# A change to a kernel

A Trainium2 kernel in Tile for eight cores. Each change is traced through the code before it is run; then its result is given, and at the end why.

## The inputs

From the reference program:

~~~python
D_MODEL = 2048
BATCH = 1
SEQ = 256
DEPTH = 1
CHUNK = 64
EPS = 1e-6
NEG_INF = -1e30
GMLP_BLOCK = 128
GMLP_GROUPS = 8
GMLP_WIDTH = 1024
GMLP_GROUP_DIM = GMLP_WIDTH // GMLP_GROUPS
ATT_HEADS = 16
ATT_HEAD_DIM = 64
ATT_WIDTH = ATT_HEADS * ATT_HEAD_DIM
LEFT_CHUNKS = 8
BAND = LEFT_CHUNKS + 1
MAX_REL = 256
N_BRANCH = 2
IN_COLS = 2 * GMLP_WIDTH + 3 * ATT_WIDTH + N_BRANCH * D_MODEL
N_GROUPS = 4
EXPERTS_PER_GROUP = 8
TOP_K = 2
D_EXPERT = 512
N_MOD = 6
kernel_name = 'hybrid_gmlp_bandattn_hmoe_adaln'
_drawn_inputs = setup_float32
def setup_float32(seed: int = 0) -> dict:
    key = jax.random.key(0)
    ks = jax.random.split(key, 24)
    f32 = jnp.float32
    L, D = DEPTH, D_MODEL
    def nrm(k, shape, scale):
        return jax.random.normal(k, shape, f32) * scale
    return {
        'x': nrm(ks[0], (BATCH, SEQ, D), 1.0),
        'c': nrm(ks[1], (BATCH, D), 1.0),
        'ada_w': nrm(ks[2], (L, D, N_MOD * D), 0.5 * D ** -0.5),
        'ada_b': nrm(ks[3], (L, N_MOD * D), 0.02),
        'norm1_g': 1.0 + nrm(ks[4], (L, D), 0.1),
        'w_in': nrm(ks[5], (L, D, IN_COLS), D ** -0.5),
        'gmlp_ln_g': 1.0 + nrm(ks[6], (L, GMLP_WIDTH), 0.1),
        'gmlp_ln_b': nrm(ks[7], (L, GMLP_WIDTH), 0.02),
        'gmlp_w_s': nrm(ks[8], (L, GMLP_GROUPS, GMLP_BLOCK, GMLP_BLOCK), GMLP_BLOCK ** -0.5),
        'gmlp_b_s': 1.0 + nrm(ks[9], (L, GMLP_GROUPS, GMLP_BLOCK), 0.1),
        'rel_bias': nrm(ks[10], (L, ATT_HEADS, 2 * MAX_REL + 1), 0.5),
        'w_branch_a': nrm(ks[11], (L, GMLP_WIDTH, D), GMLP_WIDTH ** -0.5),
        'w_branch_b': nrm(ks[12], (L, ATT_WIDTH, D), ATT_WIDTH ** -0.5),
        'w_out': nrm(ks[13], (L, D, D), D ** -0.5),
        'norm2_g': 1.0 + nrm(ks[14], (L, D), 0.1),
        'w_group': nrm(ks[15], (L, D, N_GROUPS), D ** -0.5),
        'w_expert': nrm(ks[16], (L, N_GROUPS, D, EXPERTS_PER_GROUP), D ** -0.5),
        'w1': nrm(ks[17], (L, N_GROUPS, EXPERTS_PER_GROUP, D, D_EXPERT), D ** -0.5),
        'w3': nrm(ks[18], (L, N_GROUPS, EXPERTS_PER_GROUP, D, D_EXPERT), D ** -0.5),
        'w2': nrm(ks[19], (L, N_GROUPS, EXPERTS_PER_GROUP, D_EXPERT, D), D_EXPERT ** -0.5),
        'final_g': 1.0 + nrm(ks[20], (D,), 0.1),
    }
def setup_float32(seed=0):
    import zlib
    import numpy as np
    out = dict(_drawn_inputs(seed))
    spreads = {}
    factors = {'ada_b': 2.756,
     'gmlp_ln_g': 4.019,
     'gmlp_ln_b': 30.306,
     'gmlp_b_s': 4.245,
     'rel_bias': 3.328}
    for name, (base, spread) in spreads.items():
        noise = np.random.default_rng([zlib.crc32(name.encode()), seed]).standard_normal(out[name].shape)
        drawn = base * np.exp(spread * noise) if base else spread * noise
        out[name] = jnp.asarray(drawn.astype(out[name].dtype))
    for name, factor in factors.items():
        out[name] = (out[name] * factor).astype(out[name].dtype)
    return out
def setup_inputs():
    return {k: jnp.asarray(v).astype(jnp.bfloat16) for k, v in setup_float32(0).items()}
~~~

## The kernel

This version passes the check below. Parts that the changes do not touch are left out, as marked.

~~~python
import contextlib
import concourse.bass as bass
from concourse import mybir
from concourse.masks import make_identity
from concourse.replica_groups import CoreAddress, get_dma_mask_from_physical, logical_to_physical_core_id
G = [list(range(8))]
F32 = mybir.dt.float32
BF = mybir.dt.bfloat16
ALU = mybir.AluOpType
AF = mybir.ActivationFunctionType
AX = mybir.AxisListType
EPS = 1e-6
DEPTH = 3
BUFS = 24
CAP = 128
WIN = 80
NEG = -1e30
def input_shard_spec():
    ax = ("core_a", "core_b", "hbm")
    pair = ("core_a", "core_b")
    return {
        "x": (None, "hbm", None),
        "norm2_g": (None, ax),
        "gmlp_ln_g": (None, pair),
        "gmlp_ln_b": (None, pair),
# ... lines 26 to 38 left out
class Stream:
    def __init__(self, tc, pool, bufs):
        self.tc, self.nc, self.pool, self.bufs = tc, tc.nc, pool, bufs
        self.srcs, self.tiles, self.used, self.gone, self.dmas = [], [], 0, set(), []
    def load(self, dst, src, depth=DEPTH):
        d = self.nc.sync.dma_start(out=dst, in_=src)
        if len(self.dmas) >= depth:
            self.tc.add_manual_dep(d.ins, self.dmas[-depth].ins.name, mybir.DependencyInfo(mybir.DependencyClass.Sync, mybir.DependencyReason.DATA), reason="queue depth")
        self.dmas.append(d)
    def add(self, shape, src, cut=1):
        self.srcs.append((shape, src, cut))
        return len(self.srcs) - 1
    def pump(self):
        while len(self.tiles) < len(self.srcs) and len(self.tiles) < self.used + self.bufs:
            shape, src, cut = self.srcs[len(self.tiles)]
            t = self.pool.tile(shape, BF, name=f"w{len(self.tiles)}", tag="w")
            n = shape[1] // cut
            for i in range(cut):
                if len(shape) == 4 and i:
                    for k in (0, 2):
                        self.load(t[:, i, k:k + 2], src[:, i, k:k + 2], DEPTH + 2)
                elif len(shape) == 4:
                    self.load(t[:, i], src[:, i], DEPTH + 1)
                else:
                    sl = slice(i * n, (i + 1) * n)
                    self.load(t[:, sl], src[:, sl])
            self.tiles.append(t)
    def get(self, i):
        assert i < len(self.tiles), (i, len(self.tiles))
        return self.tiles[i]
    def done(self, i):
        self.gone.add(i)
        while self.used in self.gone:
            self.used += 1
        self.pump()
def kernel(tc, ins, outs):
    nc = tc.nc
    out = outs[0]
    pid = nc.sync.partition_id()
    pv = nc.vector.partition_id()
    V, A, P_, GP = nc.vector, nc.scalar, nc.tensor, nc.gpsimd
    ET = mybir.EngineType
    with contextlib.ExitStack() as st:
        wpool = st.enter_context(tc.tile_pool(name="w", bufs=BUFS))
        sb = st.enter_context(tc.tile_pool(name="sb", bufs=1))
        ps = st.enter_context(tc.tile_pool(name="ps", bufs=8, space=bass.MemoryType.PSUM))
        st.enter_context(tc.manual_schedule(engines={ET.SP, ET.PE, ET.DVE, ET.Activation}))
        def T(shape, dt=F32, name=None, bufs=1, tag=None):
            return sb.tile(shape, dt, name=name, tag=tag or name, bufs=bufs)
        def PS(shape, dt=F32, name="p"):
            return ps.tile(shape, dt, name=name, tag="ps")
        def xchg(dst, src, name, rearrange=None):
            with tc.collective(replica_groups=G, shared_outs=[dst], sems=1, stream=name) as cc:
                (recv,) = cc.sems
                kw = {"rearrange": "R p S f -> S p R f"} if rearrange else {"repeat": "R p f -> S p R f"}
                cc.remote_dma_broadcast_einops(dst, src, remote_sem=recv, **kw)
                cc.wait_inc(recv, 16, acquire=[dst])
        PIECES = [range(i, i + 2) for i in (2, 0, 4, 6)]
        def spread(dst, src, name):
            with tc.collective(replica_groups=G, shared_outs=[dst[:]], sems=4, stream=name) as cc:
                sems = cc.sems
                for arm in tc.SwitchCoreId([ET.Pool], n=128):
                    me = arm.logical % 8
                    phys = [logical_to_physical_core_id(arm.logical - me + i, arm.node_id_4) for i in range(8)]
                    for recv, slots in zip(sems, PIECES):
                        taken, moves = 0, []
                        for i in slots:
                            r = (me // 2 ^ (3, 2, 1, 0)[i // 2]) * 2 + i % 2
                            reach = get_dma_mask_from_physical(phys[me], phys[r]) & ~taken
                            n = 4 if slots[0] < 4 else 8
                            free = [e for e in range(16) if reach >> e & 1][:n]
                            assert len(free) == n
                            mask = sum(1 << e for e in free)
                            taken |= mask
                            a = CoreAddress.from_physical(phys[r])
                            moves.append(bass.RemoteDMATransfer(dma_engine_mask=mask, srcs=[src[:, i]],
                                                                dsts=[bass.Dst(dst[:, r ^ me], rid=a.rid, pnc=a.pnc, write_sem=recv.sem)]))
                        cc.remote_dma_fused(moves)
                for recv, q, n in zip(sems, (4, 6, 2, 0), (8, 8, 16, 16)):
                    cc.wait_inc(recv, n, acquire=[dst[:, q:q + 2]])
        def swap(dst, src, name):
            with tc.collective(replica_groups=G, shared_outs=[dst], sems=1, stream=name) as cc:
                (recv,) = cc.sems
                for arm in tc.SwitchCoreId([ET.Pool], n=128):
                    me = arm.logical % 8
                    here, there = (logical_to_physical_core_id(arm.logical - me + i, arm.node_id_4) for i in (me, me ^ 1))
                    a = CoreAddress.from_physical(there)
                    mask = get_dma_mask_from_physical(here, there)
                    assert mask == 0xffff
                    cc.remote_dma_fused([bass.RemoteDMATransfer(dma_engine_mask=mask, srcs=[src], dsts=[bass.Dst(dst, rid=a.rid, pnc=a.pnc, write_sem=recv.sem)])])
                cc.wait_inc(recv, 16, acquire=[dst])
        def blocks(p):
            b = p // 2
            b1 = p // 4 * 2 + (b + 1) % 2
            return [(b1 + 2) % 4, (b + 2) % 4, b1, b]
        ws = Stream(tc, wpool, BUFS)
        x, ada, win = ins["x"], ins["ada_w"], ins["w_in"]
        xt = T([128, 2, 2048], BF, "xt", tag="b8", bufs=3)
        ws.load(xt[:, 0, :], x[0])
        def adat(part):
            c = bass.ds(pid * 256 + part * 2048, 256)
            return [ws.add([128, 8, 256], ada[0, h * 1024:(h + 1) * 1024, c].rearrange("(k p) f -> p k f", p=128)) for h in range(2)]
        odd = pid % 2
        def wcol(base, step):
            c = bass.ds((pid // 2) * 256 + base + odd * step, 256)
            return [ws.add([128, 8, 256], win[0, h * 1024:(h + 1) * 1024, c].rearrange("(k p) f -> p k f", p=128)) for h in range(2)]
        adaA = [adat(i) for i in range(2)]
        wv, wq, wk = wcol(1024, 3072), wcol(0, 2048), wcol(3072, 0)
        wgt = [ws.add([128, 8, 256], win[0, h * 1024:(h + 1) * 1024, bass.ds(pid * 256 + b, 256)].rearrange("(k p) f -> p k f", p=128))
               for b in (5120, 7168) for h in range(2)]
        wa = ws.add([128, 8, 256], ins["w_branch_a"][0].rearrange("(k p) f -> p k f", p=128))
        wb = ws.add([128, 8, 256], ins["w_branch_b"][0].rearrange("(k p) f -> p k f", p=128))
        wo = [ws.add([128, 8, 256], ins["w_out"][0, h * 1024:(h + 1) * 1024, :].rearrange("(k p) f -> p k f", p=128)) for h in range(2)]
        adaB = [adat(i) for i in range(2, 5)]
        adaC = [adat(5)]
        W1, W3, W2 = {}, {}, {}
        pblk = blocks(pid)
        def expert(d, name, g):
            if name != "w2":
                d[g] = [ws.add([128, 4, 512], ins[name][0, g, 0, h * 512:(h + 1) * 512, :].rearrange("(k p) f -> p k f", p=128)) for h in range(4)]
            else:
                d[g] = []
                for j in range(4):
                    cols = ins[name][0, g, 0, :, bass.ds(pblk[j] * 512, 512)]
                    if g == 3 and j == 3:
                        d[g].append(ws.add([128, 2, 4, 256], cols.rearrange("(k p) (c f) -> p c k f", p=128, c=2), 2))
                    else:
                        d[g].append(ws.add([128, 4, 512], cols.rearrange("(k p) f -> p k f", p=128), 2 if g == 3 and j == 2 else 1))
        for g in range(4):
            expert(W1, "w1", g)
            if g:
                expert(W2, "w2", g - 1)
            expert(W3, "w3", g)
        expert(W2, "w2", 3)
        ws.pump()
        rows = T([116, 128], BF, "rows")
        crow = T([16, 128], BF, "crow")
        A.dma_start(out=crow[:], in_=ins["c"][0].rearrange("(n f) -> n f", f=128))
        A.dma_start(out=rows[0:96, :], in_=ins["ada_b"][0].rearrange("(n f) -> n f", f=128))
        A.dma_start(out=rows[96:112, :], in_=ins["norm1_g"][0].rearrange("(n f) -> n f", f=128))
        A.dma_start(out=rows[112:114, :], in_=ins["norm2_g"][0].rearrange("(n f) -> n f", f=128))
        idf = T([128, 128], F32, "idf")
        make_identity(nc, idf[:])
        mhalf = T([128, 2], F32, "mhalf")
        GP.memset(mhalf[:], -0.5)
        one1 = T([128, 1], F32, "one1")
        V.memset(one1[:], 1.0)
        epsc = T([128, 1], F32, "epsc")
        V.memset(epsc[:], EPS)
        wsrc = T([128, 512], BF, "wsrc")
        V.memset(wsrc[:], 0.0)
        onesb = T([128, 128], BF, "onesb")
        V.memset(onesb[:], 1.0)
        eights = T([128, 128], BF, "eights")
        V.memset(eights[:], 640.0 / WIN)
        fives = T([128, 128], BF, "fives")
        V.memset(fives[:], 640.0 / CAP)
        onesf = T([128, 128], F32, "onesf")
        V.memset(onesf[:], 1.0)
        aT = [T([128, 4, 128], BF, f"aT{g}") for g in range(4)]
        for t in aT:
            V.memset(t[:], 0.0)
        S4 = T([64, 2, 4, 128], BF, "S4", tag="t2")
        V.memset(S4[:], 0.0)
        GP.affine_select(out=S4[:], in_=S4[:], compare_op=ALU.not_equal, fill=1.0, base=0, pattern=[[-128, 2], [1, 4], [-1, 128]], channel_multiplier=4)
        idb = T([128, 128], BF, "idb")
        V.tensor_copy(idb[:], idf[:])
        dum = T([128, 1], F32, "dum")
        A.activation(dum[:], one1[:], AF.Gelu)
        def rsqrt(dst, src):
            GP.tensor_tensor(out=dst, in0=src, in1=mhalf[:], op=ALU.pow)
        def warm(n):
            p = PS([128, 512], F32, "warm")
            for _ in range(n):
                P_.matmul(p[:], lhsT=wsrc[:, 0:128], rhs=wsrc[:], start=True, stop=True)
        pcT = PS([128, 16], BF, "pcT")
        P_.transpose(pcT[:], crow[:], idb[0:16, 0:16])
        th = T([128, 16], F32, "th")
        A.activation(th[:], pcT[:], AF.Tanh, scale=0.5)
        ch = T([128, 16], F32, "ch")
        V.tensor_scalar(ch[:], pcT[:], 0.5, None, op0=ALU.mult)
        cs = T([128, 16], BF, "cs")
        V.scalar_tensor_tensor(cs[:], in0=th[:], scalar=1.0, in1=ch[:], op0=ALU.add, op1=ALU.mult)
        rp = PS([128, 116], BF, "rp")
        P_.transpose(rp[:], rows[:], idb[0:116, 0:116])
        vecs = T([128, 116], F32, "vecs")
        V.tensor_copy(vecs[:, 0:114], rp[:, 0:114])
        abo = T([128, 6, 1, 2], F32, "abo")
        V.tensor_copy(abo[:], vecs[:, 0:96].rearrange("p (a s t) -> p a s t", a=6, s=8)[:, :, bass.ds(pv, 1), :])
        swap(xt[:, 1, :], xt[:, 0, :], "x")
        ss = T([128, 3], F32, "ss")
        scr = T([128, 2048], BF, "scr", tag="b4", bufs=4)
        scr1 = T([128, 1024], BF, "scr1", tag="b4", bufs=4)
        scr2 = T([128, 256], BF, "scr2")
        rin = T([128, 2], F32, "rin")
        rstd1 = T([128, 2], F32, "rstd1")
        xn = T([128, 2, 2048], BF, "xn", tag="b8", bufs=3)
        xo = T([128, 2, 256], BF, "xo")
        A.activation(scr[:], xt[:, 0, :], AF.Square, accum_out=ss[:, 0:1])
        A.activation(scr[:, 0:1024], xt[:, 1, 0:1024], AF.Square, accum_out=ss[:, 1:2])
        for tt in range(2):
            place = bass.ds(1 - pv % 2 if tt else pv % 2, 1)
            if tt:
                V.scalar_tensor_tensor(scr1[:], in0=xt[:, 1, 1024:], scalar=1.0, in1=xt[:, 1, 1024:], op0=ALU.mult, op1=ALU.mult, accum_out=ss[:, 2:3])
                V.tensor_tensor(out=ss[:, 1:2], in0=ss[:, 1:2], in1=ss[:, 2:3], op=ALU.add)
            V.tensor_scalar(rin[:, tt:tt + 1], ss[:, tt:tt + 1], 1.0 / 2048, EPS, op0=ALU.mult, op1=ALU.add)
            GP.tensor_tensor(out=rstd1[:, tt:tt + 1], in0=rin[:, tt:tt + 1], in1=mhalf[:, 0:1], op=ALU.pow)
            V.tensor_scalar(xn[:, place, :], xt[:, tt:tt + 1, :], rstd1[:, tt:tt + 1], None, op0=ALU.mult)
            V.tensor_copy(xo[:, place, :], xt[:, tt:tt + 1, bass.ds(pv * 256, 256)])
        def modulate(p, tiles, i, h):
            w = ws.get(tiles[i][h])
            for dt in range(2):
                for k in range(8):
                    P_.matmul(p[:, i, dt:dt + 1], lhsT=w[:, k, dt * 128:(dt + 1) * 128], rhs=cs[:, h * 8 + k:h * 8 + k + 1],
                              start=i == h == dt == k == 0, stop=i == len(tiles) - 1 and h == dt == 1 and k == 7)
            ws.done(tiles[i][h])
        def own(p, m0, name):
            n = p.shape[1]
            m = T([128, 2 * n], F32, name)
            V.tensor_tensor(out=m[:].rearrange("p (a t) -> p a t", t=2), in0=p[:], in1=abo[:, m0:m0 + n, 0, :], op=ALU.add)
            return m
        psA = PS([128, 2, 2], F32, "psA")
        hT0 = T([128, 16, 256], BF, "hT0", tag="b8", bufs=3)
        def xposes(q):
            tp = PS([128, 4, 256], BF, "tp")
            for j in range(4):
                for tt in range(2):
                    k = q * 4 + j
                    P_.transpose(tp[:, j, tt * 128:(tt + 1) * 128], xn[:, tt, k * 128:(k + 1) * 128], idb[:])
            if q % 2:
                A.copy(hT0[:, q * 4:q * 4 + 4, :], tp[:])
            else:
                V.tensor_copy(hT0[:, q * 4:q * 4 + 4, :], tp[:])
        modulate(psA, adaA, 0, 0)
        modulate(psA, adaA, 0, 1)
        modulate(psA, adaA, 1, 0)
        modulate(psA, adaA, 1, 1)
        mAs = own(psA, 0, "mAs")
        mAr = T([128, 8, 4], F32, "mAr")
        xchg(mAr[:], mAs[:], "modA")
        for q in range(4):
            xposes(q)
        wsp = T([64, 2, 2, 128], BF, "wsp")
        GP.dma_start(out=wsp[:], in_=ins["gmlp_w_s"][0].rearrange("g (p e) s -> p g e s", e=2))
        brow = T([1, 4, 256], BF, "brow")
        for i, src in enumerate((ins["gmlp_ln_g"][:, :], ins["gmlp_ln_b"][:, :], ins["gmlp_b_s"][0].rearrange("g t -> (g t)").unsqueeze(0), ins["final_g"][:].unsqueeze(0))):
            GP.dma_start(out=brow[:, i, :], in_=src)
        H = T([128, 4, 256], BF, "H", tag="s1")
        H32 = T([32, 4, 352], BF, "H32", tag="s5")
        rb = ins["rel_bias"][0, 0:4, :]
        GP.dma_start(out=H32[:], in_=bass.AP(rb.tensor, rb.offset + 129, [[1, 32], [513, 4], [1, 352]]))
        alt = T([128, 2, 8], F32, "alt")
        GP.memset(alt[:], 0.0)
        GP.memset(alt[:, 0, 0:8:2], 1.0)
        GP.memset(alt[:, 1, 1:8:2], 1.0)
        bitc = T([128, 6, 8], F32, "bitc")
        GP.memset(bitc[:], 0.0)
        for b in range(3):
            for i, v in ((b, 1.0), (3 + b, -1.0)):
                GP.memset(bitc[:, i, :].rearrange("p (h c l) -> p h c l", c=2, l=1 << b)[:, :, 1], v)
        J = T([128, 128], BF, "J")
        GP.memset(J[:], 0.0)
        GP.affine_select(out=J[:], in_=J[:], compare_op=ALU.not_equal, fill=1.0, base=-127, pattern=[[1, 128]], channel_multiplier=1)
        U = T([128, 128], BF, "U")
        GP.memset(U[:], 1.0)
        GP.affine_select(out=U[:], in_=U[:], compare_op=ALU.is_gt, fill=0.0, base=0, pattern=[[1, 128]], channel_multiplier=-1)
        iot = T([128, 128], BF, "iot")
        GP.iota(iot[:], pattern=[[1, 128]], base=1, channel_multiplier=0, allow_small_or_imprecise_dtypes=True)
        ball = T([128, 4, 256], BF, "ball")
        for i in range(2):
            p = PS([128, 512], F32, "pbr")
            P_.matmul(p[:], lhsT=onesb[0:1, :], rhs=brow[:, 2 * i:2 * i + 2, :], start=True, stop=True)
            A.copy(ball[:, 2 * i:2 * i + 2, :], p[:].rearrange("p (a b) -> p a b", a=2))
        lng, lnb, fgb = ball[:, 0, :], ball[:, 1, :], ball[:, 3, :]
        bsb = ball[:, 2, :].rearrange("p (g t) -> p g t", g=2)
        for i in range(2):
            p = PS([128, 2, 256], F32, "pH")
            for b in range(4):
                P_.matmul(p[32 * b:32 * b + 32], lhsT=idb[0:32, 0:32], rhs=H32[:, 2 * i:2 * i + 2, 32 * b:32 * b + 256], start=True, stop=True, tile_position=(0, 32 * b))
            A.copy(H[:, 2 * i:2 * i + 2, :], p[:])
        warm(5)
        mA = T([128, 32], F32, "mA")
        V.tensor_copy(mA[:].rearrange("p (a r t) -> p r a t", a=2, r=8), mAr[:].rearrange("p r (a t) -> p r a t", a=2))
        A1 = T([128, 16], F32, "A1")
        V.scalar_tensor_tensor(A1[:], in0=mA[:, 16:32], scalar=1.0, in1=vecs[:, 96:112], op0=ALU.add, op1=ALU.mult)
        hT = T([128, 16, 256], BF, "hT", tag="b8", bufs=3)
        for k in range(16):
            if k % 4 == 3:
                A.activation(hT[:, k, :], hT0[:, k, :], AF.Identity, bias=mA[:, k:k + 1], scale=A1[:, k:k + 1])
            else:
                V.tensor_scalar(hT[:, k, :], hT0[:, k, :], A1[:, k:k + 1], mA[:, k:k + 1], op0=ALU.mult, op1=ALU.add)
        role = T([128, 2, 1], F32, "role")
        V.tensor_copy(role[:], alt[:, :, bass.ds(pv, 1)])
        isg, isa = role[:, 0], role[:, 1]
        bits = T([128, 6, 1], F32, "bits")
        V.tensor_copy(bits[:], bitc[:, :, bass.ds(pv, 1)])
        vblk = blocks(pv)
        def tokmajor(w, tt):
            p = PS([128, 256], F32, "ptm")
            for k in range(16):
                P_.matmul(p[:], lhsT=hT[:, k, tt * 128:(tt + 1) * 128], rhs=ws.get(w[k // 8])[:, k % 8, :], start=k == 0, stop=k == 15)
            return p
        def chmajor(w, hf):
            p = PS([128, 256], F32, "pcm")
            for k in range(16):
                P_.matmul(p[:], lhsT=ws.get(w[k // 8])[:, k % 8, hf * 128:(hf + 1) * 128], rhs=hT[:, k, :], start=k == 0, stop=k == 15)
            return p
        def gone(w):
            for i in w:
                ws.done(i)
        vg = T([128, 2, 256], F32, "vg", tag="s2")
        vb = T([128, 2, 256], BF, "vb")
        lst = T([128, 2, 2], F32, "lst")
        for tt in range(2):
            p = tokmajor(wv, tt)
            A.activation(vg[:, tt, :], p[:], AF.Gelu, accum_out=lst[:, tt, 0:1])
            V.tensor_copy(vb[:, tt, :], p[:])
            V.scalar_tensor_tensor(scr2[:], in0=vg[:, tt, :], scalar=1.0, in1=vg[:, tt, :], op0=ALU.mult, op1=ALU.mult, accum_out=lst[:, tt, 1:2])
        gone(wv)
        V.tensor_scalar(lst[:], lst[:], isg, None, op0=ALU.mult)
        lsr = T([128, 8, 4], F32, "lsr")
        xchg(lsr[:], lst[:].rearrange("p a b -> p (a b)"), "ln")
        V.memset(H[0:64, :, 0:64], NEG)
        qT = T([128, 2, 256], BF, "qT")
        kT = T([128, 2, 256], BF, "kT")
        ug = T([128, 2, 256], F32, "ug", tag="s3")
        for hf in range(2):
            p = chmajor(wq, hf)
            A.activation(ug[:, hf, :], p[:], AF.Gelu)
            V.tensor_scalar(qT[:, hf, :], p[:], 0.125, None, op0=ALU.mult)
        gone(wq)
        A.activation(dum[:], one1[:], AF.Exp)
        nmx = T([128, 4, 2], F32, "nmx")
        sme = T([128, 4, 2], F32, "sme")
        pex = T([128, 4, 384], BF, "pex")
        prb = T([128, 4, 384], BF, "prb")
        pT = T([128, 4, 3, 128], BF, "pT")
        tg = T([128, 4, 256], F32, "tg", tag="b4", bufs=4)
        QS = ((0, slice(0, 128)), (1, slice(128, 384)))
        def scores(h):
            hs = slice(h % 2 * 64, h % 2 * 64 + 64)
            sc = PS([128, 384], F32, "sc")
            for i, (q, kk, off) in enumerate(((0, 0, 0), (1, 0, 1), (1, 1, 0))):
                reg = sc[:, i * 128:(i + 1) * 128]
                P_.matmul(reg, lhsT=H[:, h, off * 128:(off + 1) * 128], rhs=J[:], start=True, stop=False)
                P_.matmul(reg, lhsT=qT[hs, h // 2, q * 128:(q + 1) * 128], rhs=kT[hs, h // 2, kk * 128:(kk + 1) * 128], start=False, stop=True)
            for qt, sl in QS:
                V.tensor_reduce(out=nmx[:, h, qt:qt + 1], in_=sc[:, sl], axis=AX.X, op=ALU.max, negate=True)
            for qt, sl in QS:
                A.activation(pex[:, h, sl], sc[:, sl], AF.Exp, bias=nmx[:, h, qt:qt + 1], accum_out=sme[:, h, qt:qt + 1])
        def probs(h):
            V.reciprocal(sme[:, h, :], sme[:, h, :])
            for qt, sl in QS:
                V.tensor_scalar(prb[:, h, sl], pex[:, h, sl], sme[:, h, qt:qt + 1], None, op0=ALU.mult)
        def turn(h):
            tpp = PS([128, 3, 128], BF, "tpp")
            for i in range(3):
                P_.transpose(tpp[:, i, :], prb[:, h, i * 128:(i + 1) * 128], idb[:])
            A.copy(pT[:, h], tpp[:])
        def gate(gi, dt):
            p = PS([128, 256], F32, "pg")
            for k in range(16):
                P_.matmul(p[:], lhsT=ws.get(wgt[gi * 2 + k // 8])[:, k % 8, dt * 128:(dt + 1) * 128], rhs=hT[:, k, :], start=k == 0, stop=k == 15)
            return p
        def values(hf):
            p = PS([128, 256], F32, "py")
            for h in (2 * hf, 2 * hf + 1):
                hs = slice(h % 2 * 64, h % 2 * 64 + 64)
                vs = slice(h * 64, h * 64 + 64)
                P_.matmul(p[hs, 0:128], lhsT=vb[:, 0, vs], rhs=pT[:, h, 0, :], start=True, stop=True)
                P_.matmul(p[hs, 128:256], lhsT=vb[:, 0, vs], rhs=pT[:, h, 1, :], start=True, stop=False)
                P_.matmul(p[hs, 128:256], lhsT=vb[:, 1, vs], rhs=pT[:, h, 2, :], start=False, stop=True)
            return p
# ... lines 412 to 418 left out
        V.tensor_reduce(out=ls[:].rearrange("p a b -> p (a b)"), in_=lsr[:].rearrange("p r f -> p f r"), axis=AX.X, op=ALU.add)
        V.tensor_scalar(ls[:], ls[:], 1.0 / 1024, None, op0=ALU.mult)
        mu2 = T([128, 2], F32, "mu2")
        V.tensor_tensor(out=mu2[:], in0=ls[:, :, 0], in1=ls[:, :, 0], op=ALU.mult)
# ... lines 423 to 441 left out
        WT = T([128, 2, 128], BF, "WT")
        wtp = PS([128, 2, 2, 64], BF, "wtp")
        for g in range(2):
            for e in range(2):
                P_.transpose(wtp[:, g, e, :], wsp[:, g, e, :], idb[0:64, 0:64])
        V.tensor_copy(WT[:].rearrange("p g (t e) -> p g e t", e=2), wtp[:])
        V.memset(WT[64:128, :, 0:64], 0.0)
# ... lines 449 to 466 left out
            V.scalar_tensor_tensor(yy[:, g, :], in0=py[:], scalar=isa, in1=yt[:, g, :], op0=ALU.mult, op1=ALU.add)
            yr.append(T([128, 8, 256], BF, f"yr{g}", tag="b4", bufs=4))
            xchg(yr[g][:], yy[:, g, :], f"yy{g}")
        for dt in range(2):
            A.activation(tg[:, dt, :], pga[dt][:], AF.Tanh, scale=0.5)
        Wg = T([64, 4, 4], BF, "Wg")
        GP.dma_start(out=Wg[:], in_=ins["w_group"][0].rearrange("(p e) f -> p e f", e=4))
        We = T([64, 4, 4, 8], BF, "We")
        for g in range(4):
            GP.dma_start(out=We[:, g], in_=ins["w_expert"][0, g].rearrange("(p e) f -> p e f", e=4))
        for dt in range(2):
            p = gate(1, dt)
            A.activation(tg[:, 2 + dt, :], p[:], AF.Tanh, scale=0.5)
        ws.done(wgt[2])
        ws.done(wgt[3])
        pwr = PS([128, 2, 36], F32, "pwr")
        for dt in range(2):
            for c, w in ((slice(0, 4), Wg[:]), (slice(4, 36), We[:].rearrange("p g e f -> p e g f"))):
                for e in range(4):
                    P_.matmul(pwr[:, dt, c], lhsT=S4[:, dt, e, :], rhs=w[:, e], start=e == 0, stop=e == 3)
        Wr = T([128, 2, 36], BF, "Wr")
        A.copy(Wr[:], pwr[:])
        warm(9)
        def branch(w, which, dt):
            p = PS([128, 256], F32, "pb")
            for i in range(8):
                hf, j = i // 4, i % 4
                k = j * 2 + hf
                P_.matmul(p[:], lhsT=w[:, k, dt * 128:(dt + 1) * 128], rhs=yr[hf][:, j * 2 + which, :], start=i == 0, stop=i == 7)
            return p
        t1 = T([128, 2, 256], F32, "t1")
        t2 = T([128, 2, 256], F32, "t2", tag="t2")
        pre = T([128, 512], BF, "pre")
        for dt in range(2):
            p = branch(ws.get(wb), 1, dt)
            V.scalar_tensor_tensor(t1[:, dt, :], in0=tg[:, 2 + dt, :], scalar=1.0, in1=p[:], op0=ALU.add, op1=ALU.mult)
        ws.done(wb)
        for dt in range(2):
            p = branch(ws.get(wa), 0, dt)
            V.scalar_tensor_tensor(t2[:, dt, :], in0=tg[:, dt, :], scalar=1.0, in1=p[:], op0=ALU.add, op1=ALU.mult)
            V.tensor_tensor(out=pre[:, dt * 256:(dt + 1) * 256], in0=t1[:, dt, :], in1=t2[:, dt, :], op=ALU.add)
        ws.done(wa)
        prer = T([128, 8, 512], BF, "prer", tag="b8", bufs=3)
        xchg(prer[:], pre[:], "pre")
        xoT = T([128, 2, 256], F32, "xoT")
        pxo = PS([128, 2, 256], BF, "pxo")
        for dt in range(2):
            for tt in range(2):
                P_.transpose(pxo[:, dt, tt * 128:(tt + 1) * 128], xo[:, tt, dt * 128:(dt + 1) * 128], idb[:])
        V.tensor_copy(xoT[:], pxo[:])
        psB = PS([128, 3, 2], F32, "psB")
        for i in range(3):
            for h in range(2):
                modulate(psB, adaB, i, h)
        mB = own(psB, 2, "mB")
        def wout(dt):
            p = PS([128, 256], F32, "po")
            for k in range(16):
                P_.matmul(p[:], lhsT=ws.get(wo[k // 8])[:, k % 8, dt * 128:(dt + 1) * 128],
                          rhs=prer[:, k // 2, (k % 2) * 256:(k % 2) * 256 + 256], start=k == 0, stop=k == 15)
            return p
        po = [wout(dt) for dt in range(2)]
        ws.done(wo[0])
        ws.done(wo[1])
        g1h = T([128, 2], F32, "g1h")
        V.tensor_scalar(g1h[:], mB[:, 0:2], 0.5, None, op0=ALU.mult)
        A2 = T([128, 2], F32, "A2")
        V.scalar_tensor_tensor(A2[:], in0=mB[:, 4:6], scalar=1.0, in1=vecs[:, 112:114], op0=ALU.add, op1=ALU.mult)
        WrA = T([128, 2, 36], BF, "WrA")
        for dt in range(2):
            V.tensor_scalar(WrA[:, dt, :], Wr[:, dt, :], A2[:, dt:dt + 1], None, op0=ALU.mult)
        lgs = T([128, 75], F32, "lgs")
        x2T = T([128, 2, 256], F32, "x2T", tag="s4")
        x2b = T([128, 2, 256], BF, "x2b")
        sq = T([128, 2, 256], BF, "sq", tag="vb")
        for dt in range(2):
            V.scalar_tensor_tensor(x2T[:, dt, :], in0=po[dt][:], scalar=g1h[:, dt:dt + 1], in1=xoT[:, dt, :], op0=ALU.mult, op1=ALU.add)
            A.copy(x2b[:, dt, :], x2T[:, dt, :])
            V.tensor_tensor(out=sq[:, dt, :], in0=x2T[:, dt, :], in1=x2T[:, dt, :], op=ALU.mult)
        s2b = T([128, 2], BF, "s2b")
        V.tensor_copy(s2b[:], mB[:, 2:4])
        pc = PS([36, 1], F32, "pc")
        for dt in range(2):
            P_.matmul(pc[:], lhsT=Wr[:, dt, :], rhs=s2b[:, dt:dt + 1], start=dt == 0, stop=dt == 1)
        V.memset(lgs[:, 74:75], 0.0)
        V.tensor_copy(lgs[0:36, 74:75], pc[:])
        pl = PS([128, 2, 37], F32, "pl")
        for tt in range(2):
            for dt in range(2):
                P_.matmul(pl[:, tt, 0:36], lhsT=x2b[:, dt, tt * 128:(tt + 1) * 128], rhs=WrA[:, dt, :], start=dt == 0, stop=dt == 1)
            for dt in range(2):
                P_.matmul(pl[:, tt, 36:37], lhsT=sq[:, dt, tt * 128:(tt + 1) * 128], rhs=onesb[:, 0:1], start=dt == 0, stop=dt == 1)
        V.tensor_copy(lgs[:, 0:74], pl[:].rearrange("p a b -> p (a b)"))
        lgr = T([128, 8, 75], F32, "lgr", tag="s5")
        xchg(lgr[:], lgs[:], "lg")
        px2 = PS([128, 2, 256], F32, "px2")
        for tt in range(2):
            for dt in range(2):
                P_.transpose(px2[:, tt, dt * 128:(dt + 1) * 128], x2T[:, dt, tt * 128:(tt + 1) * 128], idf[:])
        x2 = T([128, 2, 256], F32, "x2")
        A.copy(x2[:], px2[:])
        A.activation(dum[:], one1[:], AF.Exp)
        psC = PS([128, 1, 2], F32, "psC")
        for h in range(2):
            modulate(psC, adaC, 0, h)
        mCs = own(psC, 5, "mCs")
        mCr = T([128, 8, 2], F32, "mCr")
        xchg(mCr[:], mCs[:], "mC")
        warm(16)
        lg = T([128, 75], F32, "lg")
        V.tensor_reduce(out=lg[:], in_=lgr[:].rearrange("p r f -> p f r"), axis=AX.X, op=ALU.add)
        lgv = lg[:, 0:74].rearrange("p (t f) -> p t f", t=2)
        rin2 = T([128, 2], F32, "rin2")
        V.tensor_scalar(rin2[:], lgv[:, :, 36], 1.0 / 2048, EPS, op0=ALU.mult, op1=ALU.add)
        rstd2 = T([128, 2], F32, "rstd2")
        rsqrt(rstd2[:], rin2[:])
        cdg = T([36, 36], F32, "cdg")
        V.tensor_scalar(cdg[:], idf[0:36, 0:36], lg[0:36, 74:75], None, op0=ALU.mult)
        pC36 = PS([128, 36], F32, "pC36")
        P_.matmul(pC36[:], lhsT=onesf[0:36, :], rhs=cdg[:], start=True, stop=True)
        warm(8)
        L = T([128, 2, 36], F32, "L")
        xs = T([128, 2, 256], BF, "xs")
        for tt in range(2):
            V.scalar_tensor_tensor(L[:, tt, :], in0=lgv[:, tt, 0:36], scalar=rstd2[:, tt:tt + 1], in1=pC36[:], op0=ALU.mult, op1=ALU.add)
            A.activation(xs[:, tt, :], x2[:, tt, :], AF.Copy, scale=rstd2[:, tt:tt + 1])
        gmx = T([128, 2, 1], F32, "gmx")
        V.tensor_reduce(out=gmx[:], in_=L[:, :, 0:4], axis=AX.X, op=ALU.max)
        pen = T([128, 2, 4], F32, "pen")
        V.tensor_tensor(out=pen[:], in0=L[:, :, 0:4], in1=gmx[:].to_broadcast([128, 2, 4]), op=ALU.is_ge)
        V.tensor_scalar(pen[:], pen[:], 1.0, 1e30, op0=ALU.subtract, op1=ALU.mult)
        em = T([128, 2, 4, 8], F32, "em")
        V.tensor_tensor(out=em[:], in0=L[:, :, 4:36].rearrange("p t (g e) -> p t g e", g=4), in1=pen[:].unsqueeze(3).to_broadcast([128, 2, 4, 8]), op=ALU.add)
        top = T([128, 2, 8], F32, "top")
        emf = em[:].rearrange("p t g e -> p t (g e)")
# ... lines 602 to 604 left out
        V.tensor_tensor(out=sel[:], in0=emf, in1=top[:, :, 1:2].to_broadcast([128, 2, 32]), op=ALU.is_ge)
# ... lines 606 to 624 left out
        V.tensor_reduce(out=posm[:].rearrange("p (t e) -> p t e", t=2), in_=pos4[:].rearrange("p t g e -> p t e g"), axis=AX.X, op=ALU.max)
# ... lines 626 to 634 left out
        for hf in range(2):
            for dt in range(2):
# ... lines 637 to 640 left out
                if dt:
                    A.activation(xd[:, hf * 4:hf * 4 + 4, dt, :], p[:], AF.Identity, bias=mB[:, 2 + dt:3 + dt], scale=A2[:, dt:dt + 1])
                else:
                    V.tensor_scalar(xd[:, hf * 4:hf * 4 + 4, dt, :], p[:], A2[:, dt:dt + 1], mB[:, 2 + dt:3 + dt], op0=ALU.mult, op1=ALU.add)
        warm(13)
        XT = T([128, 8, 256], BF, "XT", tag="b4", bufs=4)
        xchg(XT[:], xd[:].rearrange("p s a b -> p s (a b)"), "xd", True)
        def gate2():
            mC = T([128, 16], F32, "mC", bufs=2)
            V.tensor_copy(mC[:], mCr[:].rearrange("p r f -> p (r f)"))
            return mC
        def combine(name):
            E = T([128, 2, 36], F32, "E" + name)
# ... lines 654 to 665 left out
            cmf = T([128, 2, 4, 1], F32, "cmf" + name)
            V.tensor_copy(cmf[:], cmb[:].rearrange("p t (g e) -> p t g e", g=4)[:, :, :, bass.ds(pv, 1)])
            return cmf
        def spill():
            room = [T([128, 2, 2048], BF, f"room{i}", tag="b8", bufs=3) for i in range(3)]
            def W(i, n):
                return room[i // 2][:, i % 2, :].rearrange("p (a b) -> p a b", a=n)
            wi = 0
            mC = gate2()
            g2o = T([128, 2], F32, "g2o")
            V.tensor_copy(g2o[:], mC[:, bass.ds(pv * 2, 2)])
            g2 = T([128, 256], F32, "g2b")
            p = PS([128, 256], F32, "pg2")
# ... lines 679 to 689 left out
            for half in range(2):
# ... lines 691 to 696 left out
                for hf in range(2):
                    for dt in range(2):
                        p = PS([128, 4, 128], F32, "pd2")
                        for tt in range(2):
                            P_.matmul(p[:].rearrange("p a b -> p (a b)"), lhsT=xs[:, tt, dt * 128:(dt + 1) * 128],
                                      rhs=Pm2[:, tt, hf * 4:hf * 4 + 4, :].rearrange("p a b -> p (a b)"), start=tt == 0, stop=tt == 1)
                        V.tensor_scalar(xd2[:, hf * 4:hf * 4 + 4, dt, :], p[:], A2[:, dt:dt + 1], mB[:, 2 + dt:3 + dt], op0=ALU.mult, op1=ALU.add)
                XT2 = W(2, 8)
                xchg(XT2, xd2.rearrange("p s a b -> p s (a b)"), f"xd2{half}", True)
                V.tensor_copy(Po2[:], Pm2[:, :, bass.ds(pv, 1), :])
                pcw2 = PS([128, 4], F32, "pcw2")
                for tt in range(2):
# ... lines 709 to 711 left out
                for q in range(2):
                    tp2 = PS([128, 4, 2, 128], BF, "tp3")
                    for r in range(4):
                        for tt in range(2):
                            P_.transpose(tp2[:, r, tt, :], Pm2[:, tt, q * 4 + r, :], idb[:])
                    V.tensor_copy(PT2[:, q * 4:q * 4 + 4], tp2[:])
                Y2 = [PS([128, 512], F32, f"Z{n}") for n in range(4)]
                for g in range(4):
                    pu2 = []
                    for w in ("w1", "w3"):
                        p = PS([128, 512], F32, "up2")
                        for h in range(4):
                            t = W(4 + wi % 2, 4)
                            wi += 1
                            GP.dma_start(out=t, in_=ins[w][0, g, 0, h * 512:(h + 1) * 512, :].rearrange("(k p) f -> p k f", p=128))
                            for j in range(4):
                                k = h * 4 + j
# ... lines 729 to 735 left out
                    for j in range(4):
                        P_.transpose(tpa[:, j, :], act2[:, j * 128:(j + 1) * 128], idb[:])
                    aT2 = prb[:].rearrange("p a b -> p (a b)")[:, 0:512].rearrange("p (k f) -> p k f", k=4)
                    V.tensor_copy(aT2, tpa[:])
                    for k in range(4):
                        t = W(4 + wi % 2, 1)[:, 0, :]
                        wi += 1
                        GP.dma_start(out=t, in_=ins["w2"][0, g, 0, k * 128:(k + 1) * 128, :])
                        for n in range(4):
                            P_.matmul(Y2[n][:], lhsT=aT2[:, k, :], rhs=t[:, n * 512:(n + 1) * 512], start=g == 0 and k == 0, stop=g == 3 and k == 3)
# ... lines 746 to 757 left out
        owned = T([128, 4], F32, "owned")
        V.tensor_scalar(owned[:].unsqueeze(2), pn[:, 0:32].rearrange("p (g e) -> p g e", g=4)[:, :, bass.ds(pv, 1)], WIN / 640.0, None, op0=ALU.mult)
        keep = T([128, 1], F32, "keep")
        V.memset(keep[:], 1.0)
# ... lines 762 to 774 left out
        Po = T([128, 2, 1, 128], BF, "Po")
        V.tensor_copy(Po[:], Pm[:, :, bass.ds(pv, 1), :])
        PoC = T([128, 2, 4, 128], BF, "PoC", tag="s1")
        for tt in range(2):
# ... lines 779 to 792 left out
        def slotweights():
            pcw = PS([128, 4, 128], F32, "pcw")
            for tt in range(2):
                P_.matmul(pcw[:], lhsT=onesb[:], rhs=PoC[:, tt], start=tt == 0, stop=tt == 1)
            cwB = T([128, 4, 128], F32, "cwB", tag="s2")
            V.tensor_copy(cwB[:], pcw[:])
            return cwB
        YC = ((0, 512), (512, 512), (1024, 512), (1536, 256), (1792, 256))
        Y = [PS([128, n], F32, f"Y{c}") for c, n in YC]
        for g in range(4):
            first = nc.values_load(nums[0:1, g - 1:g], engines=(ET.PE, ET.DVE), min_val=0, max_val=CAP - WIN) if g else 0
            win = bass.ds(first, WIN)
            def up(wt, name):
                p = PS([128, 4, WIN], F32, name)
                for k in range(16):
                    for f in range(4):
                        P_.matmul(p[:, f, :], lhsT=ws.get(wt[k // 4])[:, k % 4, f * 128:(f + 1) * 128],
                                  rhs=XT[:, k // 2, bass.ds(first + (k % 2) * 128, WIN)], start=k == 0 and f == 0, stop=k == 15 and f == 3)
                    if k % 4 == 3:
                        ws.done(wt[k // 4])
                return p
# ... lines 814 to 816 left out
            if g == 0:
                cwB = slotweights()
                PT = T([128, 8, 2, 128], BF, "PT", tag="b4", bufs=4)
                for q in range(2):
                    tp2 = PS([128, 4, 2, 128], BF, "tp2")
                    for r in range(4):
                        for tt in range(2):
                            P_.transpose(tp2[:, r, tt, :], Pq[:, tt, q * 4 + r, :], idb[:])
                    V.tensor_copy(PT[:, q * 4:q * 4 + 4], tp2[:])
            V.tensor_tensor(out=sa[:], in0=sa[:], in1=cwB[:, g:g + 1, win].to_broadcast([128, 4, WIN]), op=ALU.mult)
# ... lines 827 to 834 left out
            if g == 1:
# ... lines 836 to 838 left out
                for j, b in enumerate(vblk):
                    V.tensor_copy(mCb[:, 4 * j:4 * j + 4], mC[:, bass.ds(b * 4, 4)])
                for n in range(4):
                    p = PS([128, 512], F32, "pg2")
                    for i in range(4):
                        P_.matmul(p[:, i * 128:(i + 1) * 128], lhsT=mCb[:, n * 4 + i:n * 4 + i + 1].to_broadcast([128, 128]), rhs=idb[:], start=True, stop=True)
                    A.copy(g2f[:, n * 512:(n + 1) * 512], p[:])
                x2h = [T([128, 2, 256], BF, f"x2h{i}", tag=("yy", "vn")[i]) for i in range(2)]
# ... lines 847 to 853 left out
        PZ = [PS([128, 256], F32, "pz") for tt in range(2)]
        for i, (y, (c, n)) in enumerate(zip(Y, YC)):
            if i == 0:
                for tt in range(2):
                    for j, h in enumerate(x2h):
                        P_.matmul(PZ[tt][:], lhsT=idb[:], rhs=h[:, tt, :], start=j == 0, stop=False)
            w = ws.get(W2[3][min(i, 3)])
            for k in range(4):
# ... lines 862 to 874 left out
        HALF = (slice(0, 128), slice(128, 256))
        with tc.collective(replica_groups=G, shared_outs=[finr[:], fsr[:]], sems=5, stream="fin") as cc:
            sems = cc.sems
            def send(dst, src, sem):
                cc.remote_dma_broadcast_einops(dst, src, remote_sem=sem, repeat="R p f -> S p R f")
# ... lines 880 to 898 left out
        def norm(tt):
            V.tensor_reduce(out=sf[:, tt, 0:1], in_=fsr[:, tt].rearrange("p r f -> p f r"), axis=AX.X, op=ALU.add)
            A.activation(sf[:, tt, 1:2], sf[:, tt, 0:1], AF.Sqrt, scale=1.0 / 2048, bias=epsc[:])
        norm(0)
        for tt in range(2):
            V.reciprocal(sf[:, tt, 1:2], sf[:, tt, 1:2])
            A.activation(ot[:, tt, 7:8], finr[:, tt, 7:8], AF.Copy, scale=sf[:, tt, 1:2])
            for c0, c1, c2, eng in ((0, 4, 4, nc.sync), (4, 7, 8, A)) if tt else ((0, 2, 2, nc.sync), (2, 4, 4, nc.sync), (4, 7, 8, A)):
                V.tensor_scalar(ot[:, tt, c0:c1], finr[:, tt, c0:c1], sf[:, tt, 1:2], None, op0=ALU.mult)
                eng.dma_start(out=out[0, tt * 128:tt * 128 + 128, c0 * 256:c2 * 256], in_=ot[:, tt, c0:c2].rearrange("p r f -> p (r f)"))
# ... lines 909 to 911 left out
~~~

## The check

Each version is built for the chip and then run in the instruction-level simulator with its race detector on. The run must end, and the outputs must be finite and agree with the reference within bounds. A version can fail by a data race, a semaphore race, a deadlock, NaN or inf, wrong values, a read of memory that it has not written, or a refusal by the build. The simulator fills memory that was never written with NaN and refuses most reads of bytes that still belong to an earlier tile. Tile gives a tile its slot at its first write; tiles of one tag take their slots in the order in which the code first writes them, while other ready work may be reordered; a deadlock over slots is found when the kernel is built.

## Change 1, to the kernel above

~~~diff
--- before.py
+++ after.py
@@ -135,6 +135,9 @@
         x, ada, win = ins["x"], ins["ada_w"], ins["w_in"]
         xt = T([128, 2, 2048], BF, "xt", tag="b8", bufs=3)
         ws.load(xt[:, 0, :], x[0])
+        rows = T([30, 128], BF, "rows")
+        for t in range(2):
+            nc.sync.dma_start(out=rows[t * 6:t * 6 + 6, :], in_=ins["ada_b"][0].rearrange("(a n) -> a n", a=6)[:, bass.ds(pid * 256 + t * 128, 128)])
         def adat(part):
             c = bass.ds(pid * 256 + part * 2048, 256)
             return [ws.add([128, 8, 256], ada[0, h * 1024:(h + 1) * 1024, c].rearrange("(k p) f -> p k f", p=128)) for h in range(2)]
@@ -171,12 +174,10 @@
             expert(W3, "w3", g)
         expert(W2, "w2", 3)
         ws.pump()
-        rows = T([116, 128], BF, "rows")
         crow = T([16, 128], BF, "crow")
         A.dma_start(out=crow[:], in_=ins["c"][0].rearrange("(n f) -> n f", f=128))
-        A.dma_start(out=rows[0:96, :], in_=ins["ada_b"][0].rearrange("(n f) -> n f", f=128))
-        A.dma_start(out=rows[96:112, :], in_=ins["norm1_g"][0].rearrange("(n f) -> n f", f=128))
-        A.dma_start(out=rows[112:114, :], in_=ins["norm2_g"][0].rearrange("(n f) -> n f", f=128))
+        A.dma_start(out=rows[12:28, :], in_=ins["norm1_g"][0].rearrange("(n f) -> n f", f=128))
+        A.dma_start(out=rows[28:30, :], in_=ins["norm2_g"][0].rearrange("(n f) -> n f", f=128))
         idf = T([128, 128], F32, "idf")
         make_identity(nc, idf[:])
         mhalf = T([128, 2], F32, "mhalf")
@@ -219,12 +220,11 @@
         V.tensor_scalar(ch[:], pcT[:], 0.5, None, op0=ALU.mult)
         cs = T([128, 16], BF, "cs")
         V.scalar_tensor_tensor(cs[:], in0=th[:], scalar=1.0, in1=ch[:], op0=ALU.add, op1=ALU.mult)
-        rp = PS([128, 116], BF, "rp")
-        P_.transpose(rp[:], rows[:], idb[0:116, 0:116])
-        vecs = T([128, 116], F32, "vecs")
-        V.tensor_copy(vecs[:, 0:114], rp[:, 0:114])
-        abo = T([128, 6, 1, 2], F32, "abo")
-        V.tensor_copy(abo[:], vecs[:, 0:96].rearrange("p (a s t) -> p a s t", a=6, s=8)[:, :, bass.ds(pv, 1), :])
+        rp = PS([128, 30], BF, "rp")
+        P_.transpose(rp[:], rows[:], idb[0:30, 0:30])
+        vecs = T([128, 30], F32, "vecs")
+        V.tensor_copy(vecs[:], rp[:])
+        abo = vecs[:, 0:12].rearrange("p (t a) -> p a t", t=2)
         swap(xt[:, 1, :], xt[:, 0, :], "x")
         ss = T([128, 3], F32, "ss")
         scr = T([128, 2048], BF, "scr", tag="b4", bufs=4)
@@ -255,7 +255,7 @@
         def own(p, m0, name):
             n = p.shape[1]
             m = T([128, 2 * n], F32, name)
-            V.tensor_tensor(out=m[:].rearrange("p (a t) -> p a t", t=2), in0=p[:], in1=abo[:, m0:m0 + n, 0, :], op=ALU.add)
+            V.tensor_tensor(out=m[:].rearrange("p (a t) -> p a t", t=2), in0=p[:], in1=abo[:, m0:m0 + n, :], op=ALU.add)
             return m
         psA = PS([128, 2, 2], F32, "psA")
         hT0 = T([128, 16, 256], BF, "hT0", tag="b8", bufs=3)
@@ -320,7 +320,7 @@
         mA = T([128, 32], F32, "mA")
         V.tensor_copy(mA[:].rearrange("p (a r t) -> p r a t", a=2, r=8), mAr[:].rearrange("p r (a t) -> p r a t", a=2))
         A1 = T([128, 16], F32, "A1")
-        V.scalar_tensor_tensor(A1[:], in0=mA[:, 16:32], scalar=1.0, in1=vecs[:, 96:112], op0=ALU.add, op1=ALU.mult)
+        V.scalar_tensor_tensor(A1[:], in0=mA[:, 16:32], scalar=1.0, in1=vecs[:, 12:28], op0=ALU.add, op1=ALU.mult)
         hT = T([128, 16, 256], BF, "hT", tag="b8", bufs=3)
         for k in range(16):
             if k % 4 == 3:
@@ -531,7 +531,7 @@
         g1h = T([128, 2], F32, "g1h")
         V.tensor_scalar(g1h[:], mB[:, 0:2], 0.5, None, op0=ALU.mult)
         A2 = T([128, 2], F32, "A2")
-        V.scalar_tensor_tensor(A2[:], in0=mB[:, 4:6], scalar=1.0, in1=vecs[:, 112:114], op0=ALU.add, op1=ALU.mult)
+        V.scalar_tensor_tensor(A2[:], in0=mB[:, 4:6], scalar=1.0, in1=vecs[:, 28:30], op0=ALU.add, op1=ALU.mult)
         WrA = T([128, 2, 36], BF, "WrA")
         for dt in range(2):
             V.tensor_scalar(WrA[:, dt, :], Wr[:, dt, :], A2[:, dt:dt + 1], None, op0=ALU.mult)
~~~

### Trace

1. The diff, hunk by hunk.
 - Hunk 1: `rows` shrinks from `[116, 128]` to `[30, 128]` (BF, own tag) and moves ahead of `adat`. Two SP DMAs fill rows 0:6 and 6:12 from a slice of `ada_b` that depends on `pid`.
 - Hunk 2: the ACT DMA of all 96 `ada_b` rows goes away. `norm1_g` lands in rows 12:28 and `norm2_g` in 28:30.
 - Hunk 3: `rp` becomes `[128, 30]` in one "ps" slot, the identity becomes `idb[0:30, 0:30]`, and `vecs` becomes `[128, 30]`. `abo` becomes a view of `vecs`, and its own tile and copy disappear.
 - Hunk 4: `own` indexes `abo` with three dimensions.
 - Hunks 5 and 6: `A1` reads `vecs[:, 12:28]` and `A2` reads `vecs[:, 28:30]`.

2. Does the new `ada_b` slice name the same numbers? Formerly row `r` held elements `r*128` onwards, and `abo` took column `a*16 + s*2 + t` with `s` equal to the core. That column starts at element `a*2048 + s*256 + t*128`. Now `(a n) -> a n` with `a=6` gives `[6, 2048]`, and the slice `bass.ds(pid * 256 + t * 128, 128)` makes row `a` start at `a*2048 + pid*256 + t*128`.
 - Core 0, t=0, a=0: element 0 both ways.
 - Core 3, t=1, a=4: 8192+768+128 = 9088. The old column was 64+6+1 = 71, and 71*128 = 9088.
 - Core 7, t=1, a=5: 10240+1792+128 = 12160, ending at 12288, exactly the length.
 The shard specification is partly left out, but the old load put 96 rows of 128 into `rows`, so each core sees all 12288 elements. The values agree.

3. Could the dynamic slice go out of bounds or use a register of the wrong engine? `pid` is `nc.sync.partition_id()` and the DMA is issued by `nc.sync`, as with the loads of `adat`. The largest end inside the dimension of 2048 is 7*256+128+128 = 2048. `adat(5)` needs the same range of `pid`: 10240+1792+256 = 12288. It stays in bounds with nothing to spare.

4. Destination rows. t=0 writes `rows[0:6, :]`, t=1 writes `rows[6:12, :]`, then ACT writes 12:28 and 28:30. The counts are 6+6+16+2 = 30, so every partition of the tile has a writer and none has two. Source and destination of each new DMA are `[6, 128]` with contiguous runs of 256 bytes. A start at partition 6 or 12 is a DMA address, not an operand of a compute engine. The Trainium skill's DMA page says that HWDGE picks the largest engine count up to 16 that divides both slowest dimensions, so 6 here, and that the sequencer supplies the other 10 of the 16 increments. The full count still means that all data has landed. The descriptors are few.

5. Does anything order the four DMAs, from two queues, before the transpose? Queue order would not do it. `P_.transpose(rp[:], rows[:], idb[0:30, 0:30])` reads the whole tile, and Tile records each of the four writes as a producer and generates the waits on their completion semaphores. These DMAs are plain tile accesses outside any `tc.collective` block, so no hand-written semaphore value has to be recounted. The removed third ACT write took only its own dependency with it. This suspicion is closed by the dependency tracking on `rows`.

6. Can the new SP instructions stall the weight stream or form a cycle? SP order is now the load of `xt[:, 0, :]`, the two `rows` DMAs, then the loads of `ws.pump()`. Neither new DMA goes through `Stream.load`, so `self.dmas` is the same list as before: the first pumped load still has `len(self.dmas) == 1`, and the depth edges still join the same pairs of loads. The `rows` slot has its own tag with one buffer and no earlier tenant, so the two DMAs wait for no release. ACT later issues `crow`, then rows 12:28 and 28:30. Even a wait of ACT on the earlier SP writes would point at DMAs that wait for nothing in the kernel. No cycle can pass through them.

7. Tag order. `xt` is still first under "b8", and `rows` lies between `xt` and the weight tiles without sharing "w". The "ps" order is still `pcT`, `rp`, later `warm` and `psA`. Removing `abo` and shrinking `vecs` and `rows` lowers SBUF use: `vecs` falls from 464 to 120 bytes per partition before padding, and `rows` stays at 256. Space does not grow.

8. The transpose. `rows[:]` has 30 partitions and 128 columns, the identity is `[30, 30]`, and the output is `[128, 30]` bf16, 60 bytes in one bank. The skill's PSUM page says that a 2-byte transpose writes slots in pairs and that an odd count disturbs the half-word after the last element. The output has 30 elements per partition, an even count with unit step from the start of the slot, so each pair is one aligned word. `idb[0:30, 0:30]` lies inside the tile written by `V.tensor_copy(idb[:], idf[:])`. The old version left rows 114 and 115 unwritten and copied only 114 columns; the new one has no unwritten row, so `V.tensor_copy(vecs[:], rp[:])` over all 30 columns reads only written data.

9. The view. `vecs[:, 0:12].rearrange("p (t a) -> p a t", t=2)` has shape `[128, 6, 2]`, steps 1 for `a` and 6 for `t`. Entry `(a, t)` is column `t*6 + a`, which is the transposed row `t*6 + a` of step 2.
 - `psA` (m0=0, n=2): columns 0, 6, 1, 7.
 - `psB` (m0=2, n=3): columns 2, 8, 3, 9, 4, 10.
 - `psC` (m0=5, n=1): columns 5, 11.
 `in0` is `[128, n, 2]` in PSUM, `in1` now `[128, n, 2]` in SBUF, and the output view is `(a t)`. The three shapes agree. Only one input comes from PSUM, all operands are fp32, and all start at partition 0. The view's later dimensions step inside one partition's 30 elements, the last being column 11.

10. Is `vecs` alive and unchanged at the late reads? It has its own tag with `bufs=1` and one printed writer, so the `psC` and `A2` reads find the original contents. Lifetime now extends through the view, which still refers to the tile, and the read in `own(psC, 5, "mCs")` is an ordinary access of it. Some lines are left out; every printed use of `vecs` and `abo` has been renumbered.

11. The gains. Row `12+n` holds `norm1_g[n*128:(n+1)*128]`, so column `12+n` on partition p is feature `n*128+p`, the layout that `mA[:, 16:32]` uses. Columns 28 and 29 hold the two local rows of `norm2_g`, matching `mB[:, 4:6]`. A stale 96:112 or 112:114 would be out of bounds, but both printed reads are changed.

12. Weighing. No fault was found on the printed lines. The riskiest new access is the pair of SP DMAs into `rows` with a register offset, next to ACT writes of the same tile. The whole-tile read by the transpose, with tracked producers, closes the ordering, and the arithmetic of step 2 closes the values. What remains is an unseen use of the old columns or an unknown builder rule. The forecast is that the version passes.

Verdict before the run: it passes the check (chance of passing: 92 in 100).

### Result

The version passed the check.

## Why change 1 passed

A near version read memory that it had not written, or went out of bounds:

~~~text
concourse.bass_interp.WorkerFailure: Worker process crashed during simulation: 1 (exit code 1), 2 (exit code 1), 3 (exit code 1), 5 (exit code 1), 7 (exit code 1), 8 (exit code 1)
Worker 1 raised ValueError: rows_111: access pattern [[256, 6], [1, 256]] at element offset 0, with 2-byte elements, spans bytes [0, 512) of each partition, counted from the tensor's first byte there, but the tensor's bytes there are [0, 256). On trn2 a run past the end does not wrap into the next partition: it lands on whatever is allocated after the tensor in the same one. Keep the access inside the tensor, or allocate one tensor that covers the whole range
[cut]
~~~

From that version to this one:

~~~diff
--- before.py
+++ after.py
@@ -137,5 +137,6 @@
         ws.load(xt[:, 0, :], x[0])
         rows = T([30, 128], BF, "rows")
-        nc.sync.dma_start(out=rows[0:12, :].rearrange("(a t) f -> a t f", t=2), in_=ins["ada_b"][0].rearrange("(a n f) -> a n f", a=6, f=128)[:, bass.ds(pid * 2, 2), :])
+        for t in range(2):
+            nc.sync.dma_start(out=rows[t * 6:t * 6 + 6, :], in_=ins["ada_b"][0].rearrange("(a n) -> a n", a=6)[:, bass.ds(pid * 256 + t * 128, 128)])
         def adat(part):
             c = bass.ds(pid * 256 + part * 2048, 256)
@@ -224,5 +225,5 @@
         vecs = T([128, 30], F32, "vecs")
         V.tensor_copy(vecs[:], rp[:])
-        abo = vecs[:, 0:12].rearrange("p (a t) -> p a t", t=2)
+        abo = vecs[:, 0:12].rearrange("p (t a) -> p a t", t=2)
         swap(xt[:, 1, :], xt[:, 0, :], "x")
         ss = T([128, 3], F32, "ss")
~~~

The risky place is the SBUF side of the `ada_b` loads. Twelve vectors, six parts times two halves, must land on twelve partitions in an order that `abo` can undo.

The near version used one DMA into `rows[0:12, :].rearrange("(a t) f -> a t f", t=2)`. There `a` steps two rows and `t` one whole row of 128 elements. The message shows the result: `[[256, 6], [1, 256]]`, where `t` and `f` have merged into a run of 256 elements, 512 bytes against the tensor's 256. Half of the data would leave the row inside the same partition. The deciding rule, as the message puts it, is that a run past the end of the tensor's bytes does not wrap into the next partition; the Trainium skill's DMA page gives the ground, that the partition comes from dim 0 alone.

The passing version issues one DMA per `t` into `rows[t * 6:t * 6 + 6, :]`. Dim 0 steps one row over six partitions, and the run is 128 elements, 256 bytes, exactly the row. The blocking moves to the DRAM side, `bass.ds(pid * 256 + t * 128, 128)`.

Rows are then ordered `t*6 + a`, so the view had to become `"p (t a) -> p a t"`. Its later dimensions step only columns within one partition of `vecs`, which is legal. Part `a`, half `t` reads column `t*6 + a`, the row that was written.

The trace in hindsight. The forecast was right. Steps 2, 4 and 9 decided it: source elements, destination rows, and the reordered view. Step 4 records `[6, 128]` and 256-byte runs, which is what makes the destination legal, but it never names the rule that a partition comes from dim 0 alone.

Step 5 is false in "The removed third ACT write": of the three ACT writes to `rows`, the removed one, into `rows[0:96, :]`, was the first.

Step 7 is false in "later `warm` and `psA`" as an order: `psA` is first written by `modulate(psA, adaA, 0, 0)`, before `warm(5)`.

The pass settles for the simulator the build, the register offset and the ordering before the transpose; it settles nothing about the chip. Steps 10 and 12 could not exclude a use of the old columns in the left-out lines; the pass shows none that the check catches.

To carry over. When a load is repacked onto other partitions, check that the SBUF side of each DMA steps partitions in dim 0 only and that its run fits the tile's row; then recompute the view that reads the new row order.
